# A change to a kernel

A Trainium2 kernel in raw Bass. Each change is traced through the code before it is run; then its result is given, and at the end why.

## The inputs

From the reference program:

~~~python
D_MODEL = 1024
BATCH = 1
SEQ = 128
DEPTH = 1
DEC_BATCH = 1
DEC_SEQ = 512
PAST_LEN = 128
GRID_W = 64
H_ATT = 8
HEAD_DIM = 64
D_ATT = H_ATT * HEAD_DIM
D_HYENA = 512
D_MIX = D_ATT + D_HYENA
D_IN = 3 * D_ATT + 3 * D_HYENA
NA_ROWS = 8
NA_COLS = 16
Q_BLOCK = 128
SHORT_CONV = 3
FILTER_BANDS = 16
EMB_DIM = 1 + 2 * FILTER_BANDS
FILTER_FF = 64
DECAY_TARGET = 1e-2
FAST_DECAY_PCT = 0.3
SLOW_DECAY_PCT = 1.5
MIN_DECAY = math.log(DECAY_TARGET) / SLOW_DECAY_PCT
MAX_DECAY = math.log(DECAY_TARGET) / FAST_DECAY_PCT
N_GROUPS = 4
EXPERTS_PER_GROUP = 4
N_EXPERTS = N_GROUPS * EXPERTS_PER_GROUP
TOP_K = 2
D_EXPERT = 512
N_MOD = 6
EPS = 1e-6
NEG_INF = -1e30
kernel_name = "hybrid_na_hyena_hmoe_diffusion_step"
f32 = jnp.float32
~~~

The reference program's inputs, by name, type and shape:

~~~text
x_prompt: float32 [1, 128, 1024]
x_sample: float32 [1, 512, 1024]
cache_k: float32 [1, 1, 128, 8, 64]
cache_v: float32 [1, 1, 128, 8, 64]
c: float32 [1, 1024]
c_ctx: float32 [1024]
w_ada: float32 [1, 1024, 6144]
b_ada: float32 [1, 6144]
norm1_g: float32 [1, 1024]
w_in: float32 [1, 1024, 3072]
rpb: float32 [1, 8, 15, 31]
conv_w: float32 [1, 3, 1536]
conv_b: float32 [1, 1536]
filt_w1: float32 [1, 33, 64]
filt_b1: float32 [1, 64]
filt_w2: float32 [1, 64, 64]
filt_b2: float32 [1, 64]
filt_w3: float32 [1, 64, 1024]
filt_freq: float32 [1, 64]
hyena_skip: float32 [1, 512]
gnorm_att: float32 [1, 512]
gnorm_hyena: float32 [1, 512]
w_out: float32 [1, 1024, 1024]
norm2_g: float32 [1, 1024]
router_grp_w: float32 [1, 1024, 4]
router_grp_b: float32 [1, 4]
router_exp_w: float32 [1, 1024, 16]
router_exp_b: float32 [1, 16]
w_gate: float32 [1, 16, 1024, 512]
w_up: float32 [1, 16, 1024, 512]
w_down: float32 [1, 16, 512, 1024]
final_g: float32 [1024]
~~~

## The kernel

This version passes the check below. Parts that the changes do not touch are left out, as marked.

~~~python
import math
from contextlib import ExitStack
import numpy as np
import concourse.bass as bass
from concourse import mybir
F32 = mybir.dt.float32
F16 = mybir.dt.float16
F32R = mybir.dt.float32r
I32 = mybir.dt.int32
U32 = mybir.dt.uint32
ALU = mybir.AluOpType
ACT = mybir.ActivationFunctionType
AX = mybir.AxisListType.X
P = 128
D = 1024
KT = D // P
LAT, CTX = 512, 128
TOK = LAT + CTX
NT = TOK // P
CT = NT - 1
H, DH = 8, 64
CH = 512
CB = CH // P
GRID_W, NA_ROWS, NA_COLS = 64, 8, 16
ROWS = LAT // GRID_W
FF, EMB = 64, 33
NG, EPG = 4, 4
NE = NG * EPG
FE = 512
# ... lines 30 to 36 left out
QW = 1024
# ... lines 38 to 63 left out
def fillers_out(v):
    if v == LATE_STEP:
        return []
# ... lines 67 to 72 stand in the diff
    def add(name, eng, bank=None):
        if bank is None:
            bank = turn[0] % 6
            turn[0] += 1
        jobs.append((name, bank, eng))
# ... lines 78 to 85 left out
        if layer == 0:
            add(("ckT",), "act")
# ... lines 88 to 105 stand in the diff
        for cb in range(CB):
            add(("hy", c, cb), "act")
# ... lines 108 to 123 stand in the diff
            add((c, cb), "act")
            if cb % 2:
# ... lines 126 to 169 left out
    add(("total",), "dve", 6)
    return jobs
# ... lines 172 to 183 stand in the diff
         (("ada", 2, 1), 3), (("ada", 2, 2), 2), (("ada", 2, 3), 3), (("wout", 0), 1), (("wout", 1), 2)]
CHUNKS = [c for c, _ in LOADS]
IN_SLOT = [s for _, s in LOADS]
NRING = 4
NCH = len(CHUNKS)
CHUNK = {c: i for i, c in enumerate(CHUNKS)}
ARRIVED = [16 * IN_SLOT[:i + 1].count(IN_SLOT[i]) for i in range(NCH)]
# ... lines 191 to 200 stand in the diff
    for c in CHUNKS:
        if c[0] == "ada":
            out.append(("ada", c[1]) if c[2] == ADA_PARTS - 1 else None)
        elif c[0] == "tables":
# ... lines 205 to 213 left out
def program(nc, a, outs):
    ctx = ExitStack()
    with ctx:
        def sb(name, shape, dt=F32):
            return ctx.enter_context(nc.sbuf_tensor(name, shape, dt))
        def sem(name):
            return ctx.enter_context(nc.semaphore(name))
# ... lines 221 to 239 left out
        slot = [part(f"slot{i}", kb, [P, 4 * QW], F32)[:, :] for i, kb in enumerate(slot_kb)]
# ... lines 241 to 243 left out
        big = sb("big", [P, 198 * KB])
        def at(kb, *shape):
            n = int(np.prod(shape))
            v = big[:, int(kb * KB):int(kb * KB) + n]
            if len(shape) == 1:
                return v
            names = "abcd"[:len(shape)]
# ... lines 251 to 265 stand in the diff
        ustrip = at(104, CB, UW)
        z = at(114.25, CB, UW)
        x0 = at(124.5, CB, UW)
# ... lines 269 to 275 stand in the diff
        sq = at(167, CB, TOK)
        t1 = at(0, 2, TOK)
        QT, KTt = at(134.75, CB, TOK), at(124.5, CB, TOK)
        V = at(114.25, NT, CH)
        nkb = at(188, CH)
        base = at(147, H, NA_ROWS, 3 * NA_COLS)
# ... lines 282 to 314 left out
        mcol = sb("mcol", [P, 2, KT, 2])
# ... lines 316 to 327 left out
        iota = sb("iota", [P, P + 1], F16)
# ... lines 329 to 332 left out
        zeros = dftp[:, 0, :]
# ... lines 334 to 373 left out
        wp_high, wp_low = sem("w_in_high_ok"), sem("w_in_low_ok")
# ... lines 375 to 382 stand in the diff
        b_in = [sem(f"b_ada_in{i}") for i in range(ADA_GROUPS)]
# ... lines 384 to 390 left out
        sin_arg, sin_ok = sem("sin_arg"), sem("sin_ok")
# ... lines 392 to 398 stand in the diff
        kv_out = sem("kv_out")
# ... lines 400 to 439 left out
        strip_ok, fold_ok = sem("strip_ok"), sem("fold_ok")
        y_cp = sem("y_copied")
        f_rt, f_ok, f_out = sem("f_rt"), sem("f_ok"), sem("f_out")
        def full(eng, *name):
            eng.wait_ge(pe_full, JOB[name] + 1)
            return bank[JOBS[JOB[name]][1]]
        def have(eng, *name):
            eng.wait_ge(drained[JOBS[JOB[name]][2]], ORD[name])
        def drain(ins, *name):
            return ins.then_inc(drained[JOBS[JOB[name]][2]], 1)
# ... lines 450 to 452 left out
        def win_high(act, c, r):
            i = PROJ[c][1]
            act.wait_ge(chunk_in[IN_SLOT[i]], ARRIVED[i])
            act.copy(WP[c][r][:, :], slot[IN_SLOT[i]][:, r * QW:(r + 1) * QW]).then_inc(wp_high, 1)
        def win_low(dve, c, r):
            i = PROJ[c][1]
            dve.wait_ge(wp_high, 4 * c + r + 1)
            dve.tensor_tensor(WL[IN_SLOT[i]][:, r, :], slot[IN_SLOT[i]][:, r * QW:(r + 1) * QW],
                              WP[c][r][:, :].bitcast(F32), ALU.subtract).then_inc(wp_low, 1)
# ... lines 462 to 489 left out
        def turned_half(eng, copy, b, g):
# ... lines 491 to 493 left out
            drain(copy(turned_to(b)[:, 4 * g:4 * g + 4, :].rearrange("p a b -> p (a b)"), bk[:, :]), "xrT", b, g)
        def turned_x(act, b):
            for g in range(2):
# ... lines 497 to 508 stand in the diff
        @block.sync
        def _(sp):
            sp.dma_start(net, a["net"]).then_inc(in_mlp, 16)
            sp.dma_start(mw3.rearrange("p a n -> p (a n)"), a["w3"]).then_inc(in_w3, 16)
            def load_chunk(i):
# ... lines 514 to 520 left out
                src = chunk_src(CHUNKS[i])
                if len(src.shape) == 2:
# ... lines 523 to 533 stand in the diff
            for i in range(4, NCH - 1):
                load_chunk(i)
            full(sp, "V", NT - 1)
            sp.dma_start(x, a["x"].rearrange("(t p) n -> p t n", p=P)).then_inc(in_x, 16)
            load_chunk(NCH - 1)
            sp.wait_ge(zeros_ok, 1)
            sp.dma_start(y_dram.rearrange("(p a) (b n) -> p (a b) n", p=P, n=P),
                         zeros.unsqueeze(1).broadcast_to([P, 2 * TOK * D // P // P, P])).then_inc(table_zero, 16)
# ... lines 542 to 634 left out
        def _(pool):
            n_chain = [0]
            def link(ins):
                n_chain[0] += 1
                ins.then_inc(pool_chain, 1)
                pool.wait_ge(pool_chain, n_chain[0])
            pool.memset(scond[:, :, :], 0.0).then_inc(scond_ok, 1)
# ... lines 642 to 647 stand in the diff
                                    base=0, pattern=[[1, P]], channel_multiplier=-1))
            pool.memset(over[:, :], 0).then_inc(consts_ok, 1)
            pool.dma_start(rw[:, :, :], a["rw"].rearrange("(k p) n -> p k n", p=P)).then_inc(in_small, 16)
            pool.dma_start(rb[:, :], a["rb"].partition_broadcast(P)).then_inc(in_small, 16)
            pool.dma_start(iota[:, :], a["iota"]).then_inc(in_small, 16)
            pool.dma_start(tid[:, :], a["tid"]).then_inc(in_small, 16)
            pool.dma_start(maskb[:, :, :], a["maskb"]).then_inc(in_small, 16)
            have(pool, "invp")
            pool.memset(zeros, 0.0).then_inc(zeros_ok, 1)
            for r in range(ROWS):
                pool.dma_start(base[r * NA_COLS:(r + 1) * NA_COLS].rearrange("p h r c -> p h (r c)"),
                               a["rpb"][:, :, (NA_ROWS - 1 - r) * 3 * NA_COLS:(2 * NA_ROWS - 1 - r) * 3 * NA_COLS])\
                    .then_inc(in_base, 16)
            link(pool.memset(Tm, 0.0))
            pool.wait_ge(in_small, 5 * 16)
            pool.wait_ge(in_base, 16 * ROWS)
# ... lines 664 to 666 left out
            def bias(u):
# ... lines 668 to 680 left out
            def add_up(f):
                _, b, n = f
                if ADDED[f] == 1:
                    pool.wait_ge(in_x, 16)
                have(pool, *f)
                cols = slice(n * 512, (n + 1) * 512)
                pool.tensor_tensor(x[:, b, cols], x[:, b, cols], wtmp[:, (ADDED[f] - 1) % 2, :], ALU.add).then_inc(wt2_ok, 1)
# ... lines 688 to 759 left out
        def _(act):
            n_chain = [0]
            def link(ins):
                n_chain[0] += 1
                ins.then_inc(act_chain, 1)
                act.wait_ge(act_chain, n_chain[0])
            act.dma_start(cond[:, :, :], a["cond"]).then_inc(in_cond, 16)
            act.dma_start(craw, a["ck"]).then_inc(in_ctx, 16)
# ... lines 768 to 773 left out
            act.wait_ge(in_cond, 16)
            act.wait_ge(scond_ok, 1)
            act.activation(scond[:, :, 0:2], cond[:, :, :], ACT.Silu).then_inc(cond_ok, 1)
            for layer in range(2):
                n = (FF, P)[layer]
                for i, (lo, hi) in enumerate(((0, LAT), (LAT, TOK))):
                    act.wait_ge(sin_arg, 2 * layer + i + 1)
                    act.activation(mh[layer][0:n, lo:hi], mtmp[0][0:n, lo:hi], ACT.Sin, scale=TURN).then_inc(sin_ok, 1)
# ... lines 782 to 787 stand in the diff
                                    accum_out=ss[:, 0, t:t + 1]))
            act.wait_ge(consts_ok, 2)
            act.activation(ss[:, 1, :], ss[:, 0, :], ACT.Sqrt, bias=epsb[:, :]).then_inc(x_rt, 1)
# ... lines 791 to 802 stand in the diff
            for k in range(1, KT, 2):
# ... lines 804 to 809 stand in the diff
                ins = act.activation(hT[:, k, LAT:TOK], b[:, j * P:(j + 1) * P], ACT.Identity, scale=mcol[:, 0, k, 1:2],
                                     bias=mcol[:, 1, k, 1:2])
            drain(ins, "xTp", 1)
            for k in range(KT):
                have(act, "xT", k)
                act.copy(hTh[:, k, 0:LAT], hT[:, k, 0:LAT]).then_inc(hTh_ok, 1)
                if k in (1, 3):
                    win_high(act, 0, 2 + k // 2)
# ... lines 818 to 823 stand in the diff
            def conv_input(c, cb):
                b = full(act, "hy", c, cb)
# ... lines 826 to 829 left out
                dst = ustrip[:, cb, 1:1 + LAT].rearrange("p (r b c) -> p b r c", r=ROWS, c=NA_COLS)
                drain(act.copy(dst[:, 0:CT - 1], b[:, 0:FRONT].rearrange("p (b r c) -> p b r c", r=ROWS, c=NA_COLS)), "hy", c, cb)
# ... lines 832 to 835 left out
            def conv_rest(c, pair):
                two = slice(2 * pair, 2 * pair + 2)
                b = full(act, "hyp", c, pair)[:, :].rearrange("p (a n) -> p a n", a=2)
                dst = ustrip[:, two, 1:1 + LAT].rearrange("p a (r b c) -> p b a r c", r=ROWS, c=NA_COLS)
                act.copy(dst[:, CT - 1], b[:, :, 0:P].rearrange("p a (r c) -> p a r c", c=NA_COLS))
                drain(act.copy(ustrip[:, two, LAT + 2:LAT + 2 + CTX], b[:, :, P:P + CTX]), "hyp", c, pair)
                have(act, "hyp", c, pair)
                for d in range(2 * pair, 2 * pair + 2):
                    dst = (z[:, d], ctmp[:, d % 2], x0[:, d])[c][:, 0:UW - 3]
                    if c == 1 and d >= 2:
# ... lines 846 to 853 stand in the diff
                for pair in range(2):
# ... lines 855 to 857 left out
            for t in range(NT):
                b = full(act, "zT", t)
# ... lines 860 to 876 stand in the diff
                    act.activation(sq[:, cb, :], hyoT[:, cb, :], ACT.Square).then_inc(hsq_ok, 1)
# ... lines 878 to 883 stand in the diff
                    drain(act.activation(dst[:, cb, 0:FRONT], b[:, 0:FRONT], ACT.Copy, scale=scale), ch, cb)
                    if ch == "k":
                        win_high(act, 5, cb)
# ... lines 887 to 889 left out
                    drain(act.activation(dst[:, cb - 1:cb + 1, FRONT:TOK], b[:, :].rearrange("p (a n) -> p a n", a=2), ACT.Copy,
                                         scale=scale), ch + "p", cb // 2)
                if ch == "q":
# ... lines 893 to 901 left out
                    act.dma_start(cv, a["cv"]).then_inc(in_ctx, 16)
            for t in range(NT):
                b = full(act, "V", t)
                drain(act.copy(V[:, t, :], b[:, :]), "V", t)
            b = full(act, "nk")
            drain(act.copy(nkb, b[:, :]), "nk")
            have(act, "nk")
            act.dma_start(outs["v"], V[:, CT, :]).then_inc(kv_out, 16)
# ... lines 910 to 920 left out
            def probs_turned(u):
# ... lines 922 to 925 left out
                drain(act.copy(PT[:, u % 2, 0:nk, :].rearrange("p a b -> p (a b)"), b[:, 0:nk * P]), "pt", u)
# ... lines 927 to 933 left out
            def last_x1_square(half, dst, done):
                act.wait_ge(x1_ok, half + 1)
                act.activation(sq_out[:, half * 512:(half + 1) * 512], x[:, NT - 1, half * 512:(half + 1) * 512], ACT.Square,
                               scale=1.0 / 32.0, accum_out=dst).then_inc(done, 1)
# ... lines 938 to 1056 left out
            with act.If(v > 0):
                act.wait_ge(yL_ok, 2 * KEPT)
                act.wait_ge(f_sum, 2 * NT)
                for s in range(KEPT):
                    act.copy(yout[:, s, :], x[:, 0, :]).then_inc(y_cp, 1)
# ... lines 1062 to 1065 left out
        def _(dve):
            n_chain = [0]
            def link(ins):
                n_chain[0] += 1
                ins.then_inc(dve_chain, 1)
                dve.wait_ge(dve_chain, n_chain[0])
            dve.memset(epsb[:, :], EPS).then_inc(consts_ok, 1)
            dve.wait_ge(in_mlp, 16)
            def ada(g):
# ... lines 1075 to 1079 left out
                drain(dve.tensor_tensor(m, b[:, :], b_buf[g], ALU.add), "ada", g)
# ... lines 1081 to 1087 left out
            for layer in range(2):
                n = (FF, P)[layer]
                for i, (lo, hi) in enumerate(((0, LAT), (LAT, TOK))):
# ... lines 1091 to 1094 left out
                    drain(dve.tensor_scalar(v, b[0:n, 0:hi - lo], mlp_c[0:n, layer:layer + 1], turns[0:n, :],
# ... lines 1096 to 1099 left out
                    if layer:
                        link(last)
                        last = dve.memset(mtmp[0][FF:P, lo:lo + 1], 0.0)
                    last.then_inc(sin_arg, 1)
# ... lines 1104 to 1123 stand in the diff
            mc = b[:, :].rearrange("p (q v h r) -> p v h q r", q=4, v=2, r=QUAD)
            for v, dst in ((0, mcol[:, 1]), (1, mraw)):
                ins = dve.tensor_copy(dst.rearrange("p (h q) c -> p h q c", q=4), mc[:, v, :, :, 0:2])
            drain(ins, "mcol")
            have(dve, "mcol")
            dve.scalar_tensor_tensor(out=mcol[:, 0], in0=mraw, scalar=1.0,
# ... lines 1130 to 1136 stand in the diff
                dve.tensor_tensor(hTl[part], hT[part], hTh[part].bitcast(F32), ALU.subtract).then_inc(hTl_ok, 1)
            for k in range(0, KT, 2):
                b = full(dve, "xT", k)
                drain(dve.tensor_scalar(hT[:, k, 0:LAT], b[:, :], mcol[:, 0, k, 0:1], mcol[:, 1, k, 0:1],
# ... lines 1141 to 1147 left out
            drain(ins, "xTp", 0)
            for r in range(4):
                if r:
                    win_low(dve, 0, r)
# ... lines 1152 to 1160 stand in the diff
                    win_low(dve, c + 1, r)
                for cb in range(CB):
                    n += 1
                    dst = (z[:, cb], ctmp[:, cb % 2], x0[:, cb])[c][:, 0:UW - 3]
                    w = cwb[:, HYROW[c], cb, :]
                    dve.wait_ge(tap_ok, n)
# ... lines 1167 to 1171 left out
                    if c == 1:
                        dve.tensor_tensor(z[:, cb, 0:UW - 3], z[:, cb, 0:UW - 3], dst, ALU.mult).then_inc(z_ok, 1)
# ... lines 1174 to 1180 left out
            drain(dve.tensor_tensor(Kp[:, 1, :], re[:, :], Kp[:, 1, :], ALU.mult), "ufp", 0)
            drain(dve.tensor_tensor(Kp[:, 0, :], im[:, :], Kp[:, 0, :], ALU.mult), "ufp", 1)
# ... lines 1183 to 1191 stand in the diff
                link(dve.tensor_tensor(ytmp[:, 1], si, ki, ALU.mult))
                dve.tensor_tensor(ki, sr, ki, ALU.mult)
                link(dve.tensor_tensor(kr, si, kr, ALU.mult))
                dve.tensor_tensor(sr, ytmp[:, 0], ytmp[:, 1], ALU.subtract)
                link(dve.tensor_tensor(si, ki, kr, ALU.add))
                dve.tensor_tensor(K[:, kt, 0], SD[:, kt, 0], SD[:, kt, 1], ALU.add)
                dve.tensor_tensor(K[:, kt, 1], SD[:, kt, 0], SD[:, kt, 1], ALU.subtract).then_inc(y_ok, 1)
                dve.wait_ge(y_ok, kt + 2)
# ... lines 1200 to 1203 left out
            for cb in range(CB):
                b = full(dve, "inv", cb)
                by_parity = "p (m a) -> p m a"
                drain(dve.scalar_tensor_tensor(out=t1[:, cb % 2, 0:LAT].rearrange(by_parity, a=2),
# ... lines 1208 to 1220 left out
            drain(ins, "invp")
            have(dve, "invp")
            for cb in range(CB):
                dve.tensor_tensor(hyoT[:, cb, LAT:TOK], t1[:, cb % 2, cb // 2 * P:cb // 2 * P + P],
                                  x0[:, cb, LAT + 1:LAT + 1 + CTX], ALU.mult).then_inc(hyo_ok, 1)
# ... lines 1226 to 1231 left out
            drain(dve.tensor_copy(ss[:, 5, :], b[:, 0:NT]), "hst")
# ... lines 1233 to 1271 left out
                drain(dve.tensor_copy(ss[:, 3, b:b + 1], bk[:, b:b + 1]), "ast", b)
# ... lines 1273 to 1279 left out
            def shifted_half(b, g):
                cols = slice(g * 512, (g + 1) * 512)
# ... lines 1282 to 1314 left out
            def weighted(f):
# ... lines 1316 to 1321 left out
                cols = slice(n * 512, (n + 1) * 512)
# ... lines 1323 to 1603 left out
        def _(pe):
            def open_bank(*name):
                j = JOB[name]
                prev = [q for q in range(j) if JOBS[q][1] == JOBS[j][1]]
                if prev:
                    have(pe, *JOBS[prev[-1]][0])
                return bank[JOBS[j][1]]
            def close(ins):
                ins.then_inc(pe_full, 1)
            def group(out, terms, start=True):
                for i, (l, r) in enumerate(terms):
                    ins = pe.matmul(out, l, r, start=(i == 0), stop=(i == len(terms) - 1))
                return ins
            def chunk(c):
                i = CHUNK[c]
                pe.wait_ge(chunk_in[IN_SLOT[i]], ARRIVED[i])
                return slot[IN_SLOT[i]]
            def turn(out, src):
                return pe.transpose(out, src, ident[:, :])
            pe.wait_ge(consts_ok, 2)
            def ada(g, part):
# ... lines 1625 to 1635 left out
            pe.wait_ge(in_mlp, 16)
            for layer in range(2):
# ... lines 1638 to 1644 left out
                if layer == 0:
                    pe.wait_ge(in_ctx, 16)
# ... lines 1647 to 1653 left out
            for t in range(NT):
                if t in (0, CT):
                    pe.wait_ge(sin_ok, 3 + t // CT)
                for d in range(2):
                    b = open_bank("filt", t, d)
                    close(pe.matmul(b[:, :], mh[1][:, t * P:(t + 1) * P], mw3[:, d, :], start=True, stop=True))
                if t == 1:
                    ada(0, 1)
            def context(jobp, tile_p):
# ... lines 1663 to 1698 stand in the diff
                for i, (u, v) in enumerate(((0, 0), (0, 1), (1, 0))):
# ... lines 1700 to 1707 left out
            def win_parts(c, k, lo, hi):
                cols = slice(k % 2 * 512 + lo, k % 2 * 512 + hi)
# ... lines 1710 to 1724 left out
            def project_first():
                banks = [open_bank("hy", 0, cb) for cb in range(CB)]
                for k in range(KT):
# ... lines 1728 to 1730 left out
                    for cb in range(CB):
                        ins = products(banks[cb][:, 0:FRONT], win_parts(0, k, cb * P, (cb + 1) * P), input_parts(k, 0, FRONT),
# ... lines 1733 to 1738 stand in the diff
                    bp = open_bank("hyp", 0, cb // 2)
                    ins = split_group(bp[:, cb % 2 * rest:(cb % 2 + 1) * rest],
                                      [(win_parts(0, k, cb * P, (cb + 1) * P), input_parts(k, FRONT, TOK)) for k in range(KT)])
# ... lines 1742 to 1745 left out
            for c in range(1, 3):
                project(("hy", c), ("hyp", c), c)
                if c == 1:
                    ada(1, 1)
                    ada(1, 2)
# ... lines 1751 to 1766 stand in the diff
            for cb in range(CB):
# ... lines 1768 to 1774 stand in the diff
            for cb in range(CB):
                ins = group(b[:, cb * P:(cb + 1) * P], [(Kp[:, ri, cb * P:(cb + 1) * P], dftp[:, 2 + ri, :])
                                                        for ri in range(2)])
# ... lines 1778 to 1798 left out
            pe.wait_ge(in_ctx, 32)
# ... lines 1800 to 1821 left out
            def values(v):
# ... lines 1823 to 1827 left out
                for j in range(1 + len(kts)):
                    for u in heads(v):
                        h = u % H
                        cols = slice(h * DH, (h + 1) * DH)
# ... lines 1832 to 1938 left out
            def step(p, i, s, m=None):
# ... lines 1940 to 1942 left out
                for w, freed in ((0, sil_ok), (1, hid_ok)):
# ... lines 1944 to 1946 left out
                    for r in range(4):
                        pe.wait_ge(low_ok[w], n * 4 + (r + 1))
                        for k in range(2):
                            cols = slice(k * FE, (k + 1) * FE)
# ... lines 1951 to 1962 left out
                if m != 0:
# ... lines 1964 to 1967 left out
                    for f in range(FE // P):
# ... lines 1969 to 1971 left out
                        for half in range(2):
                            cols = slice(half * 512, (half + 1) * 512)
# ... lines 1974 to 2020 left out
            with pe.If(v > 0):
                pe.wait_ge(f_mul, 2 * NT)
                with pe.Fori(1, NT + 1) as p:
                    one_pass(p)
# ... lines 2025 to 2042 stand in the diff
        th = 2 * np.pi * ((2 * k + 1) * n % (4 * L)) / (4 * L)
# ... lines 2044 to 2055 stand in the diff
    for kind, b in enumerate((0, 1, LAT // P - 1)):
        for p in range(P):
            qc = b * NA_COLS + p % NA_COLS
            cs = min(max(qc - NA_COLS // 2, 0), GRID_W - NA_COLS)
# ... lines 2060 to 2066 stand in the diff
        "tid": (np.arange(NT)[None, :] * P + np.arange(P)[:, None] - BASE).astype(np.float16),
    }
def kernel(**inp):
# ... lines 2070 to 2072 left out
    def cols(v):
# ... lines 2074 to 2079 left out
    latent = g["x_sample"][0].reshape(ROWS, CT, NA_COLS, D).transpose(1, 0, 2, 3).reshape(LAT, D)
    taps = np.stack([*g["conv_w"][0], g["conv_b"][0]], 0)
# ... lines 2082 to 2088 stand in the diff
    net[:, TOK + 3 * FF:TOK + 3 * FF + 3] = np.tile(np.stack([g["filt_b1"][0], g["filt_b2"][0], g["filt_freq"][0]], 1), (2, 1))
    arrays = {
        "x": np.concatenate([latent, g["x_prompt"][0]], 0),
# ... lines 2092 to 2098 left out
        "net": net, "w3": np.tile(np.concatenate([g["filt_w3"][0][:, :CH], g["filt_w3"][0][:, CH:]], 0), (1, 2)),
# ... lines 2100 to 2118 left out
~~~

## The check

Each version is built for the chip and then run in the instruction-level simulator with its race detector on. The run must end, and the outputs must be finite and agree with the reference within bounds. A version can fail by a data race, a semaphore race, a deadlock, NaN or inf, wrong values, a read of memory that it has not written, or a refusal by the build. The simulator fills memory that was never written with NaN and refuses most reads of bytes that still belong to an earlier tile. The race detector takes semaphore waits and drains, with what follows from them, as order. Queue order serves between TensorE's matmuls and transposes, except in the row-tile case below; on another engine it does not order a compute instruction's write after an earlier compute instruction's read, whatever the distance. It also counts as data races, when nothing orders them, two engines on one PSUM bank and 32-partition quadrant, reads included; two matmuls from different row tiles of one tiling mode into one bank and quadrant; and two Pool instructions in which different Q7 cores both read or both write the same 16 partitions, the cores being counted from each operand's start partition. A wait on an engine's compute instruction covers its earlier compute instructions. Most reads of SBUF or PSUM bytes last written under another tensor's name are refused, padding included.

## Change 1, to the kernel above

~~~diff
--- before.py
+++ after.py
@@ -67,6 +67,7 @@
     return (FILL[v - 1] if v == LATE_STEP + 1 else []) + FILL.get(v, [])
 def stat_of(v):
     return v // PAIRS - 1 if v > PAIRS and v % PAIRS == 2 and v // PAIRS <= NT else None
+PHASES = (2, 0, 3, 1)
 def psum_jobs():
     jobs = []
     turn = [0, 0]
@@ -88,18 +89,18 @@
     for t in range(NT):
         for d in range(2):
             add(("filt", t, d), "dve")
-    for kt in range(2):
-        for par in (1, 0):
-            for ri in range(2):
-                add(("kf", kt, ri, par), "act" if par else "dve")
-            if (kt, par) == (0, 0):
-                add(("ada", 0), "dve", 7)
-            if (kt, par) == (1, 1):
-                add(("mcol",), "dve", 6)
-    for k in range(KT):
+    for par in (1, 0):
+        add(("kf", 0, 0, par), "act" if par else "dve")
+    add(("ada", 0), "dve", 7)
+    for k in range(2):
+        add(("xT", k), "act" if k % 2 else "dve")
+    add(("mcol",), "dve", 6)
+    for k in range(2, KT):
         add(("xT", k), "act" if k % 2 else "dve")
     for g in range(2):
         add(("xTp", g), "act" if g else "dve")
+    for par in (1, 0):
+        add(("kf", 0, 1, par), "act" if par else "dve", 7 - par)
     for ri in range(2):
         add(("kfp", ri), "act")
     for c in range(3):
@@ -108,16 +109,18 @@
             if cb % 2 and c > 0:
                 add(("hyp", c, cb // 2), "act")
         if c == 0:
+            for ri in range(2):
+                for par in (1, 0):
+                    add(("kf", 1, ri, par), "act" if par else "dve", 7 - par)
             for pair in range(2):
                 add(("hyp", c, pair), "act")
     for t in range(NT):
         add(("zT", t), "act")
     for ri in range(2):
         add(("ufp", ri), "dve")
-    for kt in range(2):
-        for par in (1, 0):
-            for ri in range(2):
-                add(("uf", kt, ri, par), "act" if par else "dve")
+    for ri in range(2):
+        for r in PHASES:
+            add(("uf", ri, r), "act" if r >= 2 else "dve")
     add(("ada", 1), "dve", 7)
     for c in "qk":
         for cb in range(CB):
@@ -172,12 +175,13 @@
 JOBS = psum_jobs()
 JOB = {name: i for i, (name, _, _) in enumerate(JOBS)}
 ORD = {}
-LATER = {("ast", NT - 1): ("wa", NT - 1, 0)}
+LATER = {("ast", NT - 1): ("wa", NT - 1, 0), ("mcol",): ("xT", 0), ("kf", 1, 0, 1): ("hy", 0, 0),
+         **{("hy", 0, cb): ("hy", 0, cb + 1) for cb in range(CB - 1)}}
 for _name, _bank, _eng in JOBS:
     if _name not in LATER.values():
-        for _n in (_name, LATER.get(_name)):
-            if _n is not None:
-                ORD[_n] = 1 + sum(1 for n in ORD if JOBS[JOB[n]][2] == _eng)
+        while _name is not None:
+            ORD[_name] = 1 + sum(1 for n in ORD if JOBS[JOB[n]][2] == _eng)
+            _name = LATER.get(_name)
 LOADS = [(("ada", 0, 0), 0), (("ada", 0, 1), 1), (("ada", 0, 2), 2), (("ada", 0, 3), 3), (("win", WVH), 0),
          (("win", WX1), 1), (("win", WX0), 2), (("ada", 1, 0), 3), (("ada", 1, 1), 3), (("ada", 1, 2), 0),
          (("win", WQ), 1), (("tables",), 3), (("ada", 1, 3), 2), (("win", WK), 2), (("ada", 2, 0), 1), (("win", WV), 1),
@@ -191,10 +195,12 @@
 ESLOTS = 6
 ESLOT = [1, 2, 0, 3, 4, 5]
 PROJ = [(w, CHUNK[("win", w)]) for w in HY + [WQ, WK, WV]]
-WIN_KB = [[167, 171, 140, 125], [182, 186, 190, 194], [167, 171, 140, 178],
+WIN_KB = [[167, 171, 133.5, 125], [182, 186, 190, 194], [167, 171, 140, 178],
           [188, 192, 167, 171], [178, 182, 188, 192], [0, 4, 8, 12]]
 HYROW = range(3)
 HALF = LAT // 2
+FORWARD = 2 * 4 * P
+TABLES = FORWARD + 2 * 2 * 2 * HALF
 FRONT = 3 * P
 def last_jobs():
     out = []
@@ -251,15 +257,15 @@
             return v.rearrange(f"p ({' '.join(names)}) -> p {' '.join(names)}",
                                **{x: s for x, s in zip(names[1:], shape[1:])})
         x = at(64, NT, D)
-        s_flt, d_flt = at(104, NT, CH), at(114, NT, CH)
-        dec = at(124, NT, CH)
-        net = at(134, TOK + 3 * FF + 4)
+        s_flt, d_flt = at(104, NT, CH), at(114.25, NT, CH)
+        dec = at(124.25, NT, CH)
+        net = at(134.25, TOK + 3 * FF + 4 + 2 * NT)
+        decay = net[:, TOK + 3 * FF + 4:TOK + 3 * FF + 4 + 2 * NT].rearrange("p (a t) -> p a t", t=NT)
         zf = net[:, 0:TOK]
-        mw3 = at(137.5, 2, CH)
-        mh = [at(141.5, TOK), at(144, TOK)]
+        mw3 = at(137.75, 2, CH)
+        mh = [at(141.75, TOK), at(144.25, TOK)]
         K, Kp = at(147, 2, 2, 2, CH), at(163, 2, CH)
-        fwd = at(84, 2, 2, 2, HALF)
-        kodd = at(92, 2, 2, CH)
+        kodd = [at(129.5, 2, CH), at(178, 2, CH)]
         mtmp = [at(167, TOK), at(169.5, TOK)]
         xn = at(178, NT, D)
         UW = 644
@@ -269,7 +275,7 @@
         ctmp = at(134.75, 2, UW)
         zt = at(178, NT, CH)
         SD = at(0, 2, 2, 2, CH)
-        uodd = at(135, 2, 2, CH)
+        uodd = [at(135, 2, CH), at(139, 2, CH)]
         ytmp = at(178, 2, 2, CH)
         yptmp = [at(175, CH), at(145, CH)]
         hyoT = at(104, CB, TOK)
@@ -375,8 +381,8 @@
         pe_full = sem("pe_bank_full")
         drained = {"act": sem("act_bank_drained"), "dve": sem("dve_bank_drained")}
         chunk_in = [sem(f"chunk_in{i}") for i in range(NRING)]
-        in_mlp, in_w3, in_dec, in_cond, in_small, in_x, in_base, in_ctx = (
-            sem(n) for n in ("in_mlp", "in_w3", "in_dec", "in_cond", "in_small", "in_x", "in_base", "in_ctx"))
+        in_mlp, in_w3, iota_ok, dec_ok, in_cond, in_small, in_x, in_base, in_ctx = (
+            sem(n) for n in ("in_mlp", "in_w3", "channel_numbers_ok", "decay_ok", "in_cond", "in_small", "in_x", "in_base", "in_ctx"))
         in_dft, in_fwd, in_cols = sem("in_dft"), sem("in_forward_table"), sem("in_cols")
         x_in = [sem(f"x_tile_in{t}") for t in range(NT)]
         mcol_ok = sem("mcol_ok")
@@ -392,7 +398,7 @@
         filt_ok = sem("filt_ok")
         x_rt, x_rs, xn_ok = sem("x_rt"), sem("x_rs"), sem("xn_ok")
         conv_ok, z_ok = sem("conv_ok"), sem("z_ok")
-        tap_ok = sem("conv_tap_ok")
+        tap_ok, sets_ok = sem("conv_tap_ok"), sem("frequency_sets_ok")
         y_ok = sem("y_ok")
         hyo_ok, hsq_ok, hg_ok = sem("hyo_ok"), sem("hsq_ok"), sem("hyena_gained")
         hrt = sem("h_root")
@@ -497,12 +503,14 @@
                 turned_half(act, act.copy, b, g)
         def chunk_src(c):
             if c[0] == "tables":
-                return a["dft"]
+                return a["dft"][:, 0:TABLES]
             if c[0] == "ada":
                 return a["w_ada"][c[2] * 2 * P:(c[2] + 1) * 2 * P, c[1] * AW:(c[1] + 1) * AW].rearrange("(k p) n -> p k n", p=P)
             w = {"win": a["w_in"], "wout": a["w_out"]}[c[0]]
             return w[:, c[1] * 512:(c[1] + 1) * 512].rearrange("(k p) n -> p k n", p=P)
         def chunk_view(i):
+            if CHUNKS[i][0] == "tables":
+                return slot[IN_SLOT[i]][:, 0:TABLES].rearrange("p (k n) -> p k n", n=512)
             return slot[IN_SLOT[i]].rearrange("p (k n) -> p k n", n=AW if CHUNKS[i][0] == "ada" else 512)
         pairs = NE // 2
         block = ctx.enter_context(nc.Block())
@@ -523,11 +531,12 @@
                     src = src.rearrange("p (k n) -> p k n", n=512)
                 sp.dma_start(chunk_view(i), src).then_inc(chunk_in[IN_SLOT[i]], 16)
             load_chunk(0)
-            sp.dma_start(dec, a["dec"].rearrange("(t p) n -> p t n", p=P)).then_inc(in_dec, 16)
             load_chunk(1)
             for t in range(NT):
                 sp.dma_start(x[:, t, :], a["x"][t * P:(t + 1) * P, :]).then_inc(x_in[t], 16)
-            sp.dma_start(fwd.rearrange("p a b c d -> p (a b c d)"), a["dft"][:, 0:8 * HALF]).then_inc(in_fwd, 16)
+            for kt in range(2):
+                sp.dma_start(K[:, kt, 0].rearrange("p b n -> p (b n)"),
+                             a["dft"][:, TABLES + kt * 2 * CH:TABLES + (kt + 1) * 2 * CH]).then_inc(in_fwd, 16)
             load_chunk(2)
             load_chunk(3)
             sp.dma_start(dftp[:, :, :], a["dftp"]).then_inc(in_dft, 16)
@@ -642,6 +651,8 @@
             link(pool.memset(ident[:, :], 0.0))
             link(pool.affine_select(out=ident[:, :], in_=ident[:, :], compare_op=ALU.not_equal, fill=1.0,
                                     base=0, pattern=[[-1, P]], channel_multiplier=1))
+            pool.iota(dec[:, NT - 1, :], pattern=[[1, CH]], base=0, channel_multiplier=0,
+                      allow_small_or_imprecise_dtypes=True).then_inc(iota_ok, 1)
             link(pool.memset(ones[:, :], 1.0))
             link(pool.memset(ones16[:, :], 1.0))
             link(pool.affine_select(out=tri[:, :], in_=ones16[:, :], compare_op=ALU.is_gt, fill=0.0,
@@ -782,6 +793,11 @@
                 if layer == 0:
                     b = full(act, "ckT")
                     drain(act.copy(ckT[:, :, :].rearrange("p a b -> p (a b)"), b[:, :]), "ckT")
+            act.wait_ge(iota_ok, 1)
+            act.wait_ge(in_mlp, 16)
+            for t in range(NT):
+                act.activation(dec[:, t, :], dec[:, NT - 1, :], ACT.Exp, scale=decay[:, 0, t:t + 1],
+                               bias=decay[:, 1, t:t + 1]).then_inc(dec_ok, 1)
             for t in range(NT):
                 act.wait_ge(x_in[t], 16)
                 link(act.activation(xn[:, t, :], x[:, t, :], ACT.Square, scale=1.0 / 32.0,
@@ -791,12 +807,10 @@
             act.wait_ge(x_rs, 1)
             for t in range(NT):
                 act.activation(xn[:, t, :], x[:, t, :], ACT.Copy, scale=ss[:, 2, t:t + 1]).then_inc(xn_ok, 1)
-            for kt in range(2):
-                for ri in range(2):
-                    b = full(act, "kf", kt, ri, 1)
-                    drain(act.copy(kodd[:, kt, ri, :], b[:, :]), "kf", kt, ri, 1)
-            for r in range(2):
-                win_high(act, 0, r)
+            def odd_half(kt, ri):
+                b = full(act, "kf", kt, ri, 1)
+                drain(act.copy(kodd[kt][:, ri, :], b[:, :]), "kf", kt, ri, 1)
+            odd_half(0, 0)
             act.wait_ge(in_cols, 48)
             act.wait_ge(xn_ok, NT)
             act.wait_ge(mcol_ok, 1)
@@ -804,6 +818,8 @@
                 b = full(act, "xT", k)
                 drain(act.activation(hT[:, k, 0:LAT], b[:, :], ACT.Identity, scale=mcol[:, 0, k, 0:1],
                                      bias=mcol[:, 1, k, 0:1]), "xT", k)
+                if k in (3, 5):
+                    win_high(act, 0, k // 2 - 1)
             b = full(act, "xTp", 1)
             for j in range(4):
                 k = 4 + j
@@ -818,6 +834,7 @@
             for g in range(2):
                 have(act, "xTp", g)
             act.copy(hTh[:, :, LAT:TOK], hT[:, :, LAT:TOK]).then_inc(hTh_ok, 1)
+            odd_half(0, 1)
             for ri in range(2):
                 b = full(act, "kfp", ri)
                 drain(act.copy(Kp[:, ri, :], b[:, :]), "kfp", ri)
@@ -846,8 +863,10 @@
                         act.wait_ge(z_ok, d - 1)
                     act.activation(dst, ustrip[:, d, 1:UW - 2], ACT.Identity, scale=cwb[:, HYROW[c], d, 1:2],
                                    bias=cwb[:, HYROW[c], d, 3:4]).then_inc(tap_ok, 1)
+            odd_half(1, 0)
             for cb in range(CB):
                 conv_input(0, cb)
+            odd_half(1, 1)
             for pair in range(2):
                 conv_rest(0, pair)
             for c in range(1, 3):
@@ -860,17 +879,17 @@
                 drain(act.copy(zt[:, t, :], b[:, :]), "zT", t)
             for r in range(2, 4):
                 win_high(act, 3, r)
-            for kt in range(2):
-                for ri in range(2):
-                    b = full(act, "uf", kt, ri, 1)
-                    drain(act.copy(uodd[:, kt, ri, :], b[:, :]), "uf", kt, ri, 1)
+            for ri in range(2):
+                for r in (2, 3):
+                    b = full(act, "uf", ri, r)
+                    drain(act.copy(uodd[ri][:, r - 2, :], b[:, :]), "uf", ri, r)
             def store_rows(g):
                 for q in range(4):
                     n = (4 * g + q) * 512
                     act.dma_start(m_dram[:, n:n + 512], mrow[g][q * QUAD:q * QUAD + 2, :]).then_inc(m_out[g - 1], 16)
-            full(act, "uf", 1, 1, 0)
+            full(act, "uf", 1, 1)
             load_bias(1)
-            have(act, "uf", 1, 1, 0)
+            have(act, "uf", 1, 1)
             def hyena_gain():
                 act.wait_ge(hyo_ok, CB)
                 for cb in range(CB):
@@ -878,6 +897,7 @@
                 act.wait_ge(hsq_ok, CB)
                 for cb in range(CB):
                     act.activation(hyoT[:, cb, :], hyoT[:, cb, :], ACT.Copy, scale=chn[:, 1, cb:cb + 1]).then_inc(hg_ok, 1)
+            act.wait_ge(sets_ok, 1)
             for ch, dst, scale in (("q", QT, -DH ** -0.5), ("k", KTt, 1.0)):
                 for cb in range(CB):
                     b = full(act, ch, cb)
@@ -1104,20 +1124,39 @@
                 if layer == 0:
                     dve.wait_ge(in_w3, 16)
                     dve.tensor_scalar(mw3[FF:P, 1, :], mw3[FF:P, 0, :], -1.0, None, ALU.mult).then_inc(w3n_ok, 1)
-            dve.wait_ge(in_dec, 16)
             for t in range(NT):
+                dve.wait_ge(dec_ok, NT if t == NT - 1 else t + 1)
                 for d, dst in enumerate((s_flt, d_flt)):
                     b = full(dve, "filt", t, d)
                     drain(dve.tensor_tensor(dst[:, t, :], b[:, :], dec[:, t, :], ALU.mult), "filt", t, d)
             dve.wait_ge(x_rt, 1)
             dve.reciprocal(ss[:, 2, :], ss[:, 1, :]).then_inc(x_rs, 1)
-            def fold(job, kt, odd, dst):
+            def fold(kt, ri):
+                b = full(dve, "kf", kt, ri, 0)
+                have(dve, "kf", kt, ri, 1)
+                odd = kodd[kt][:, ri, :]
+                dve.tensor_tensor(K[:, kt, 0, ri, :], b[:, :], odd, ALU.add)
+                drain(dve.tensor_tensor(K[:, kt, 1, ri, :], b[:, :], odd, ALU.subtract), "kf", kt, ri, 0)
+            def phase_pair(ri, r):
+                b = full(dve, "uf", ri, r)
+                have(dve, "uf", ri, r + 2)
+                two = uodd[ri][:, r, :]
+                dve.tensor_tensor(SD[:, r, 0, ri, :], b[:, :], two, ALU.add)
+                ins = dve.tensor_tensor(SD[:, 1, 1, ri, :] if r == 0 else two, b[:, :], two, ALU.subtract)
+                drain(ins, "uf", ri, r)
+            def frequency_sets():
                 for ri in range(2):
-                    b = full(dve, job, kt, ri, 0)
-                    have(dve, job, kt, ri, 1)
-                    dve.tensor_tensor(dst[:, 0, ri, :], b[:, :], odd[:, kt, ri, :], ALU.add)
-                    drain(dve.tensor_tensor(dst[:, 1, ri, :], b[:, :], odd[:, kt, ri, :], ALU.subtract), job, kt, ri, 0)
-            fold("kf", 0, kodd, K[:, 0])
+                    have(dve, "uf", ri, 1)
+                a, c, e = SD[:, 0, 0], SD[:, 1, 0], SD[:, 1, 1]
+                link(dve.tensor_tensor(SD[:, 0, 1], a, c, ALU.subtract))
+                link(dve.tensor_tensor(a, a, c, ALU.add))
+                d_re, d_im = uodd[0][:, 1, :], uodd[1][:, 1, :]
+                dve.tensor_tensor(c[:, 0], e[:, 0], d_im, ALU.subtract)
+                link(dve.tensor_tensor(c[:, 1], e[:, 1], d_re, ALU.add))
+                dve.tensor_tensor(e[:, 0], e[:, 0], d_im, ALU.add)
+                dve.tensor_tensor(e[:, 1], e[:, 1], d_re, ALU.subtract).then_inc(sets_ok, 1)
+                dve.wait_ge(sets_ok, 1)
+            fold(0, 0)
             ada(0)
             dve.wait_ge(in_cols, 48)
             b = full(dve, "mcol")
@@ -1130,7 +1169,6 @@
                                      in1=g1c[:, :].unsqueeze(2).broadcast_to([P, KT, 2]),
                                      op0=ALU.add, op1=ALU.mult).then_inc(mcol_ok, 1)
             dve.wait_ge(mcol_ok, 1)
-            fold("kf", 1, kodd, K[:, 1])
             def input_low(k):
                 dve.wait_ge(hTh_ok, k + 1)
                 part = (slice(None), k, slice(0, LAT)) if k < KT else (slice(None), slice(None), slice(LAT, TOK))
@@ -1152,9 +1190,13 @@
                 input_low(2 * r)
                 input_low(2 * r + 1)
             input_low(KT)
+            fold(0, 1)
             full(dve, "kfp", 1)
+            fold(1, 0)
             for lo, hi in ((0, 1), (LAT + 1, LAT + 2), (UW - 2, UW)):
                 dve.memset(ustrip[:, :, lo:hi], 0.0).then_inc(strip_ok, 1)
+            fold(1, 1)
+            have(dve, "kf", 1, 1, 0)
             n = 0
             for c in range(3):
                 for r in range(4 if c < 2 else 2):
@@ -1183,9 +1225,10 @@
             have(dve, "ufp", 1)
             link(dve.tensor_tensor(Kp[:, 1, :], Kp[:, 1, :], Kp[:, 0, :], ALU.add))
             dve.tensor_tensor(Kp[:, 0, :], p0, p1, ALU.subtract).then_inc(y_ok, 1)
-            for kt in range(2):
-                fold("uf", kt, uodd, SD[:, kt])
-            have(dve, "uf", 1, 1, 0)
+            for ri in range(2):
+                for r in range(2):
+                    phase_pair(ri, r)
+            frequency_sets()
             for kt in range(2):
                 sr, si, kr, ki = SD[:, kt, :, 0], SD[:, kt, :, 1], K[:, kt, :, 0], K[:, kt, :, 1]
                 dve.tensor_tensor(ytmp[:, 0], sr, kr, ALU.mult)
@@ -1663,36 +1706,42 @@
                 for ri in range(2):
                     b = open_bank(jobp, ri)
                     close(pe.matmul(b[:, :], dftp[:, ri, :], tile_p[ri], start=True, stop=True))
-            def spectrum(job, kt, F, tiles, parities=(1, 0)):
-                for par in parities:
-                    for ri in range(2):
-                        b = open_bank(job, kt, ri, par)
-                        close(group(b[:, :], [(F[:, par, ri, t, kt * P:(kt + 1) * P], tiles[ri][:, 2 * par + t, :])
-                                              for t in range(2)]))
+            def filter_spectrum(kt, ri):
+                F = K[:, kt, 0, ri, :].rearrange("p (a t k) -> p a t k", a=2, k=P)
+                for par in (1, 0):
+                    b = open_bank("kf", kt, ri, par)
+                    close(group(b[:, :], [(F[:, par, t, :], (s_flt, d_flt)[ri][:, 2 * t + par, :]) for t in range(2)]))
+            def spectrum(ri, F):
+                for r in PHASES:
+                    b = open_bank("uf", ri, r)
+                    close(pe.matmul(b[:, :], F[:, r, :], zt[:, r, :], start=True, stop=True))
+            def turn_input(k):
+                b = open_bank("xT", k)
+                for t in range(CT):
+                    ins = turn(b[:, t * P:(t + 1) * P], xn[:, t, k * P:(k + 1) * P])
+                close(ins)
             have(pe, "filt", NT - 1, 1)
-            pe.wait_ge(in_fwd, 16)
-            spectrum("kf", 0, fwd, (s_flt, d_flt))
+            pe.wait_ge(in_fwd, 32)
+            filter_spectrum(0, 0)
             ada(0, 2)
             ada(0, 3)
-            spectrum("kf", 1, fwd, (s_flt, d_flt), (1,))
+            pe.wait_ge(xn_ok, NT)
+            for k in range(2):
+                turn_input(k)
             have(pe, "ada", 0)
             b = open_bank("mcol")
             for q in range(4):
                 ins = turn(b[:, q * P:(q + 1) * P], mrow[0][:, q * P:(q + 1) * P])
             close(ins)
-            spectrum("kf", 1, fwd, (s_flt, d_flt), (0,))
-            pe.wait_ge(xn_ok, NT)
-            for k in range(KT):
-                b = open_bank("xT", k)
-                for t in range(CT):
-                    ins = turn(b[:, t * P:(t + 1) * P], xn[:, t, k * P:(k + 1) * P])
-                close(ins)
+            for k in range(2, KT):
+                turn_input(k)
             for g in range(2):
                 b = open_bank("xTp", g)
                 for j in range(4):
                     k = 4 * g + j
                     ins = turn(b[:, j * P:(j + 1) * P], xn[:, CT, k * P:(k + 1) * P])
                 close(ins)
+            filter_spectrum(0, 1)
             pe.wait_ge(in_dft, 16)
             context("kfp", (s_flt[:, CT, :], d_flt[:, CT, :]))
             def products(out, l, r, first, last):
@@ -1733,6 +1782,8 @@
                                        k == 0, k == KT - 1)
                         if k == KT - 1:
                             close(ins)
+                for ri in range(2):
+                    filter_spectrum(1, ri)
                 pe.wait_ge(hTl_ok, KT + 1)
                 rest = TOK - FRONT
                 for cb in range(CB):
@@ -1751,16 +1802,17 @@
             pe.wait_ge(z_ok, CB)
             for t in range(NT):
                 b = open_bank("zT", t)
-                lo = 2 * P * (t % 2) + t // 2
-                cols = slice(lo, lo + 2 * P - 1, 2) if t < CT else slice(LAT + 1, LAT + 1 + CTX)
+                cols = slice(t, LAT, CT) if t < CT else slice(LAT + 1, LAT + 1 + CTX)
                 for cb in range(CB):
                     ins = turn(b[:, cb * P:(cb + 1) * P], z[:, cb, cols])
                 close(ins)
             have(pe, "zT", NT - 1)
-            F = chunk(("tables",)).rearrange("p (d a b t k) -> p d a b t k", d=2, a=2, b=2, k=HALF)
+            tables = chunk(("tables",))
+            forward = tables[:, 0:FORWARD].rearrange("p (b r k) -> p b r k", b=2, k=P)
+            inverse = tables[:, FORWARD:TABLES].rearrange("p (a b t k) -> p a b t k", a=2, b=2, k=HALF)
             context("ufp", (zt[:, CT, :], zt[:, CT, :]))
-            for kt in range(2):
-                spectrum("uf", kt, F[:, 0], (zt, zt))
+            for ri in range(2):
+                spectrum(ri, forward[:, ri])
             ada(1, 3)
             project(("q",), ("qp",), 3)
             pe.wait_ge(y_ok, 3)
@@ -1768,7 +1820,7 @@
                 b = open_bank("inv", cb)
                 for par in range(2):
                     ins = group(b[:, par * HALF:(par + 1) * HALF],
-                                [(K[:, kt, par, ri, cb * P:(cb + 1) * P], F[:, 1, par, ri, kt, :])
+                                [(K[:, kt, par, ri, cb * P:(cb + 1) * P], inverse[:, par, ri, kt, :])
                                  for ri in range(2) for kt in range(2)])
                 close(ins)
             b = open_bank("invp")
@@ -2025,18 +2077,17 @@
                 sums(1)
 def constants():
     f = np.float32
-    feats, decs = [], []
-    lo, hi = math.log(1e-2) / 1.5, math.log(1e-2) / 0.3
-    deltas = np.abs(np.linspace(lo, hi, CH))
+    feats, times = [], []
+    lo, hi = abs(math.log(1e-2) / 1.5), abs(math.log(1e-2) / 0.3)
     fb = np.linspace(1e-4, 15, 16)[:, None]
     for L in (LAT, CTX):
         t = np.linspace(0.0, 1.0, L)[None, :]
         w = 2.0 * np.pi * np.arange(L)[None, :] / L
         if L == LAT:
-            order = np.r_[0:L:2, 1:L:2]
+            order = np.concatenate([np.arange(r, L, 4) for r in range(4)])
             t, w = t[:, order], w[:, order]
         feats.append(np.concatenate([t, np.cos(fb * w), -np.sin(fb * w)], axis=0))
-        decs.append(np.exp(-t.T * deltas[None, :]))
+        times.append(t[0])
     def transforms(L):
         n, k = np.arange(L)[:, None], np.arange(L)[None, :]
         th = np.pi * ((2 * k + 1) * n % (4 * L)) / (2 * L) * 1.0
@@ -2044,12 +2095,16 @@
         return np.cos(th), -np.sin(th)
     def parities(m):
         return np.stack([m[0::2], m[1::2]], 0)
-    forward, inverse = [], []
-    for m in transforms(LAT):
-        m = m[:, :LAT // 2]
-        forward.append(parities(m).reshape(2, 2, P, LAT // 2).transpose(2, 0, 1, 3))
+    forward, inverse, filters = [], [], []
+    for m, mirrored in zip(transforms(LAT), (1.0, -1.0)):
+        forward.append(m[:, :P].reshape(P, 4, P))
+        m = np.concatenate([m[:, :P], mirrored * m[:, 2 * P - 1:P - 1:-1]], 1)
         inverse.append(parities(m / LAT).reshape(2, LAT // 2, 2, P).transpose(3, 0, 2, 1))
-    dft = np.concatenate([np.stack(forward, 2).reshape(P, -1), np.stack(inverse, 2).reshape(P, -1)], 1)
+        filters.append(m.reshape(P, 2, 2, 2, P).transpose(0, 3, 2, 1, 4))
+    dft = np.concatenate([np.stack(forward, 1).reshape(P, -1), np.stack(inverse, 2).reshape(P, -1),
+                          np.stack(filters, 2).reshape(P, -1)], 1)
+    t = np.concatenate(times).reshape(NT, P).T
+    decay = np.concatenate([-t * (hi - lo) / (CH - 1), -t * lo], 1)
     c, s = transforms(CTX)
     dftp = np.stack([c, s, c.T / CTX, s.T / CTX], 1)
     maskb = np.full((P, 3, 3 * NA_COLS), 1e30)
@@ -2060,7 +2115,7 @@
             kc = (b - 1) * NA_COLS + np.arange(3 * NA_COLS)
             maskb[p, kind, (kc >= cs) & (kc < cs + NA_COLS)] = 0.0
     return {
-        "zf": np.concatenate(feats, 1).astype(f), "dec": np.concatenate(decs, 0).astype(f),
+        "zf": np.concatenate(feats, 1).astype(f), "decay": decay.astype(f),
         "dft": dft.astype(f), "dftp": dftp.astype(f), "maskb": maskb.astype(f),
         "iota": np.tile(np.arange(P + 1, dtype=np.float16), (P, 1)),
         "toks": np.tile(np.arange(TOK, dtype=np.float16), (P, 1)),
@@ -2082,7 +2137,8 @@
     padded = np.pad(g["rpb"][0], ((0, 0), (0, 0), (NA_COLS, NA_COLS)))
     shifted = np.stack([padded[:, :, NA_COLS - 1 - c:4 * NA_COLS - 1 - c] for c in range(NA_COLS)], 0)
     made = constants()
-    net = np.zeros((P, TOK + 3 * FF + 4), np.float32)
+    net = np.zeros((P, TOK + 3 * FF + 4 + 2 * NT), np.float32)
+    net[:, TOK + 3 * FF + 4:] = made.pop("decay")
     net[0:EMB, 0:TOK] = made.pop("zf")
     net[0:EMB, TOK:TOK + FF] = g["filt_w1"][0]
     net[0:FF, TOK + FF:TOK + 3 * FF] = np.tile(g["filt_w2"][0], (1, 2))
~~~

### Trace

1. Hunks in the diff's order.
- `PHASES = (2, 0, 3, 1)` is added.
- `psum_jobs` moves "kf", "xT" and "mcol", puts kf(0,1,·) and kf(1,·,·) on banks 6 and 7, and renames the "uf" jobs to (ri, r).
- `LATER`/`ORD` become chains.
- `WIN_KB[0][2]` goes from 140 to 133.5. `FORWARD` = 1024, `TABLES` = 3072.
- Layout of `big`: d_flt 114.25, dec 124.25, net 134.25 with `decay` inside it, mw3 137.75, mh 141.75 and 144.25, kodd at 129.5 and 178, uodd at 135 and 139.
- Semaphores: `iota_ok`, `dec_ok`, `sets_ok` added; `in_dec` removed.
- The tables chunk is shortened. The `dec` DMA is removed. The filter table is loaded into `K[:, kt, 0]` on `in_fwd`.
- Pool writes channel numbers into `dec[:, NT - 1, :]`. ScalarE makes the decay with five Exp activations.
- ScalarE: `odd_half` calls are spread out, win_high(0,0/1) moves, uodd is per ri, and a `sets_ok` wait is added.
- VectorE: `dec_ok` waits, `fold(kt, ri)`, `phase_pair`, `frequency_sets`.
- PE: `filter_spectrum`, `spectrum(ri, F)`, zT column order, table views.
- Host constants: sample order, tables and `decay`.

2. Job order against PE close order. Jobs: kf(0,0,1), kf(0,0,0), ada 0, xT 0, xT 1, mcol, xT 2..7, xTp 0/1, kf(0,1,1), kf(0,1,0), kfp 0/1, hy(0,0..3), kf(1,0,1), kf(1,0,0), kf(1,1,1), kf(1,1,0), hyp(0,·). PE runs `filter_spectrum(0, 0)`, ada(0,2), ada(0,3), two `turn_input`, mcol, six more, two xTp, `filter_spectrum(0, 1)`, context, the four hy closes at `k == KT - 1`, `filter_spectrum(1, ri)`, then hyp. The orders agree.

3. Drain order. On VectorE `ORD` gives mcol, then xT 0 through LATER, then xT 2; the code drains mcol before the even xT loop. On ScalarE the chain gives kf(1,0,1), hy(0,0), hy(0,1), hy(0,2), hy(0,3), kf(1,1,1), hyp. The code is `odd_half(1, 0)`, four `conv_input(0, cb)`, `odd_half(1, 1)`, `conv_rest`. Both agree.

4. Could banks 6 and 7 close a cycle? kf(0,1,1) on bank 6 waits for mcol, and kf(0,1,0) on bank 7 for ada 0. kf(1,1,1) waits for kf(1,0,1), drained by `odd_half(1, 0)`. kf(1,1,0) waits for kf(1,0,0), drained by `fold(1, 0)`, which needs kfp and kf(1,0,1). None of these waits needs a later PE group. The first call of ada(1, ·) is in left-out lines.

5. Filter table in K. The two DMAs write `K[:, 0, 0]` and `K[:, 1, 0]`, 4 KiB each, and PE waits `in_fwd` 32, both in full. `fold(kt, ri)` overwrites `K[:, kt, 0, ri]` after `full(dve, "kf", kt, ri, 0)`, which is the last group reading it. Closed.

6. Layout. net holds 640 + 192 + 4 + 10 = 846 floats, 3.30 KiB, ending at 137.55, below 137.75. dec ends at 134.25. kodd[0] spans 129.5 to 133.5 inside dec; its first write follows kf(0,0,1), and PE began that after `have(pe, "filt", NT - 1, 1)`, so the dec reads are finished. WP[0][2] starts at 133.5, where kodd[0] ends. ustrip ends at 104 + 10.06 = 114.06, clear of d_flt at 114.25.

7. ustrip over s_flt. kf(1,0,0) reads s_flt tiles 0 and 2 while ScalarE, past kf(1,0,1), enters `conv_input(0, 0)`, which writes from 104 KiB. A `strip_ok` wait before the copy would order it, since the memsets follow `fold(1, 0)`. Lines 826 to 829, which stand before the copy, are left out, so nothing is concluded.
z over d_flt: `conv_rest(0, pair)` waits for hyp, a later job than kf(1,1,0). Closed.

8. The decay. Pool writes `dec[:, 4, :]` and increments `iota_ok`; ScalarE waits for it and for `in_mlp`, so the first read is of written bytes. The loop:
`act.activation(dec[:, t, :], dec[:, NT - 1, :], ACT.Exp, scale=decay[:, 0, t:t + 1], ...).then_inc(dec_ok, 1)`.
t = 0 reads dec[4] and writes dec[0]; t = 2 reads dec[4] and writes dec[2]; t = 3 reads dec[4] and writes dec[3]; t = 4 reads dec[4] and writes dec[4].
Is the write of t = 4 ordered after the reads of t = 0..3? Those are separate ScalarE instructions. Each increments `dec_ok`, but ScalarE never waits on it inside the loop, and `link` is not used. Only VectorE waits on `dec_ok`, and nothing from VectorE returns to ScalarE between the activations. By the check's rule, queue order on ScalarE does not order a write after an earlier read. The four reads and the write of partitions 0..127, 132.25 to 134.25 KiB, are unordered. This is a data race on every schedule.
Values would be right: scale −t(hi−lo)/511 times the channel plus −t·lo is the old exponent.

9. `phase_pair(ri, r)`, `two = uodd[ri][:, r, :]`. For r = 0 the add writes `SD[:, 0, 0, ri]` and the subtract `SD[:, 1, 1, ri]`; no conflict. For r = 1 the add reads `two` into `SD[:, 1, 0, ri]`, and the next instruction writes `two` in place. No link or wait stands between them, so this is a second write after an unordered read, on VectorE. The Trainium skill's DRAIN warning in the VectorE page also says that the pipeline flush is not a data fence.

10. `frequency_sets`. `have(dve, "uf", ri, 1)` covers both ri. `SD[:, 0, 1]` = a − c is linked, then a = a + c is linked. c0 = e0 − d_im comes before the linked c1 = e1 + d_re, and only then are e0 and e1 overwritten. Every read before these overwrites is covered by a link. Closed; here the waits that steps 8 and 9 lack are present.

11. Phase signs. With samples 4m + r, a = phase 0 + phase 2, e = phase 0 − phase 2, c = 1 + 3 and d = 1 − 3. c0 = e_re − d_im and c1 = e_im + d_re form e + i·d, and the other set forms e − i·d, matching the mirrored columns with the sine negated. No fault seen. The loaded tables chunk has 6 × 512 = 3072 columns, which agrees with `TABLES`.

12. Ranking. The decay loop's in-place last activation is met first and is certain; the in-place subtract of `phase_pair` is a later fault of the same kind. No build refusal or deadlock appears in the printed lines. The forecast is a data race, first at `dec[:, NT - 1, :]` on ScalarE.

Verdict before the run: it fails with a data race (chance of passing: 12 in 100).

### Result

The version passed the check. It also gave the right result on a Trainium2 chip.

## Why change 1 passed

A near version failed with a data race:

~~~text
RaceCondition: Single-core race (core 0)
READ(big) without proper synchronization with prior op WRITE(big) which is DVE instruction #62, but this READ is only synchronized with DVE instructions through #59.
Prior Instruction I-2780 : DVE Memset out=[dt.float32@big_set+27266:[[50688, 128], [644, 4], [1, 2]]] mode=Const constant=0  update:S[strip_ok]++1
Current Instruction I-5311 :  PE Matmult wait:S[dve_bank_drained]>=24 out=[dt.float32@bank7_set:[[512, 128], [1, 512]]] in=[dt.float32@big_set+29184:[[50688, 128], [1, 512]], dt.float32@big_set+40192:[[50688, 128], [1, 128]]] start_tensor_calc=True stop_tensor_calc=False tile_size=(128, 128) tile_position=(0, 0) 
~~~

From that version to this one:

~~~diff
--- before.py
+++ after.py
@@ -258,11 +258,11 @@
                                **{x: s for x, s in zip(names[1:], shape[1:])})
         x = at(64, NT, D)
-        s_flt, d_flt = at(104, NT, CH), at(114, NT, CH)
-        dec = at(124, NT, CH)
-        net = at(134, TOK + 3 * FF + 4 + 2 * NT)
+        s_flt, d_flt = at(104, NT, CH), at(114.25, NT, CH)
+        dec = at(124.25, NT, CH)
+        net = at(134.25, TOK + 3 * FF + 4 + 2 * NT)
         decay = net[:, TOK + 3 * FF + 4:TOK + 3 * FF + 4 + 2 * NT].rearrange("p (a t) -> p a t", t=NT)
         zf = net[:, 0:TOK]
-        mw3 = at(137.5, 2, CH)
-        mh = [at(141.5, TOK), at(144, TOK)]
+        mw3 = at(137.75, 2, CH)
+        mh = [at(141.75, TOK), at(144.25, TOK)]
         K, Kp = at(147, 2, 2, 2, CH), at(163, 2, CH)
         kodd = [at(129.5, 2, CH), at(178, 2, CH)]
~~~

The riskiest point is `d_flt` beside `ustrip`. In the earlier kernel every filter spectrum preceded "kfp", so `full(dve, "kfp", 1)` protected the strip memsets. The change moves `filter_spectrum(1, ri)` behind the first projection, and the memsets now follow only `fold(1, 0)`. That fold's `full` on kf(1,0,0) covers PE's `s_flt` reads; kf(1,1,·) still reads `d_flt`.

`ustrip` starts at element 26624 and holds 4 × 644 = 2576, so it ends at 29200. The near version's `d_flt` began at 29184 (114 KiB). The memset at 27266, fourth row, writes 29198 and 29199, inside tile 0. The matmul named reads 29184 onward with 40192, which is `K[:, 1, 0, 1]`: kf(1,1,0) on bank 7. Here `d_flt = ... at(114.25, NT, CH)` begins at 29248, 48 elements past the strip. The deciding rule is byte overlap with no wait between, from the code and the message.

The in-place ScalarE and VectorE writes also passed. The stated check says queue order does not order a write after an earlier read; the run reported none here. In both places the writing instruction also reads the same bytes itself; that this is why is likely, not shown. The Trainium skill gives both engines strict FIFO queues, and the chip run was right.

The trace in hindsight. The forecast was wrong. Step 8 called `act.activation(dec[:, t, :], dec[:, NT - 1, :], ACT.Exp, ...)` a race "on every schedule". It assumed that the overwrite of `dec[:, NT - 1, :]` after these earlier reads is reported even when the overwriting instruction reads those bytes itself. Nothing printed states that exception, but the code shows that t = 4 is an in-place update, which step 8 did not weigh as a separate case.

Step 9 repeated this for `two` in `phase_pair`. It also misapplied the DRAIN warning, which concerns a read after a write, whereas the add and subtract form a write after a read. The passing version contains both places. Step 12 ranked both as faults, the first as certain, on the same ground.

Step 6 did visit the real risk: ustrip's end at 114.06 against `d_flt` at 114.25. It gave the gap one clause and never said that kf(1,1,·) still reads `d_flt` after the memsets. Step 7 considered `s_flt` and `z` and noted that the memsets follow `fold(1, 0)`, but did not set the memsets against the `d_flt` reads of kf(1,1,·).

To carry over. When reads are moved later past a reuse of memory, compute the new tensor's end in elements against each buffer still being read. Treat an in-place update of bytes the same engine just read as a case of its own before calling it a certain race.
